# A change to a kernel

A Trainium2 kernel in raw Bass. Each change is traced through the code before it is run; then its result is given, and at the end why.

## The inputs

From the reference program:

~~~python
D_MODEL = 1024
BATCH = 1
SEQ = 512
DEPTH = 1
DEC_BATCH = 8
DEC_SEQ = 16
PAST_LEN = 128
CHUNK = 64
N_HEADS = 8
HEAD_DIM = 64
V_DIM = 2 * HEAD_DIM
QK_WIDTH = N_HEADS * 2 * HEAD_DIM
ATTN_WIDTH = N_HEADS * V_DIM
ATTN_SCALE = HEAD_DIM ** -0.5
Q_BLOCK = 128
C_CONV = D_MODEL
CONV_K = 31
SPLITS = [QK_WIDTH, 2 * QK_WIDTH, 2 * QK_WIDTH + ATTN_WIDTH, 2 * QK_WIDTH + ATTN_WIDTH + 2 * C_CONV]
W_IN_COLS = SPLITS[-1] + 2 * D_MODEL
PEER_HEADS = 8
N_KEYS = 128
N_EXPERTS = N_KEYS * N_KEYS
PEER_TOPK = 16
D_KEY = 256
D_KEY_HALF = D_KEY // 2
PEER_BLOCK = 128
EPS = 1e-6
NEG_INF = -1e30
kernel_name = "chunk_causal_diffattn_conformer_peer"
_drawn_inputs = setup_inputs
def setup_inputs(seed: int = 0) -> dict:
    key = jax.random.key(seed)
    ks = jax.random.split(key, 32)
    f32 = jnp.float32
    def nrm(k, shape, scale):
        return jax.random.normal(k, shape, f32) * scale
    L = DEPTH
    return {
        "x_prompt": nrm(ks[0], (BATCH, SEQ, D_MODEL), 1.0),
        "x_sample": nrm(ks[1], (DEC_BATCH, DEC_SEQ, D_MODEL), 1.0),
        "cache_k": nrm(ks[2], (L, DEC_BATCH, PAST_LEN, N_HEADS, 2, HEAD_DIM), 1.0),
        "cache_v": nrm(ks[3], (L, DEC_BATCH, PAST_LEN, N_HEADS, V_DIM), 1.0),
        "cache_conv": nrm(ks[4], (L, DEC_BATCH, CONV_K - 1, C_CONV), 1.0),
        "g_mix": 1.0 + nrm(ks[5], (L, D_MODEL), 0.02),
        "w_in": nrm(ks[6], (L, D_MODEL, W_IN_COLS), D_MODEL ** -0.5),
        "b_gate": nrm(ks[7], (L, 2 * D_MODEL), 0.01),
        "g_qn": 1.0 + nrm(ks[8], (L, HEAD_DIM), 0.02),
        "g_kn": 1.0 + nrm(ks[9], (L, HEAD_DIM), 0.02),
        "lam_q1": nrm(ks[10], (L, HEAD_DIM), 0.1),
        "lam_k1": nrm(ks[11], (L, HEAD_DIM), 0.1),
        "lam_q2": nrm(ks[12], (L, HEAD_DIM), 0.1),
        "lam_k2": nrm(ks[13], (L, HEAD_DIM), 0.1),
        "g_sub": 1.0 + nrm(ks[14], (L, V_DIM), 0.02),
        "w_attn_out": nrm(ks[15], (L, ATTN_WIDTH, D_MODEL), ATTN_WIDTH ** -0.5),
        "w_dw": nrm(ks[16], (L, CONV_K, 1, C_CONV), CONV_K ** -0.5),
        "b_dw": nrm(ks[17], (L, C_CONV), 0.01),
        "g_cln": 1.0 + nrm(ks[18], (L, C_CONV), 0.02),
        "b_cln": nrm(ks[19], (L, C_CONV), 0.01),
        "w_conv_out": nrm(ks[20], (L, C_CONV, D_MODEL), C_CONV ** -0.5),
        "w_out": nrm(ks[21], (L, D_MODEL, D_MODEL), D_MODEL ** -0.5),
        "g_ffn": 1.0 + nrm(ks[22], (L, D_MODEL), 0.02),
        "w_pq": nrm(ks[23], (L, D_MODEL, PEER_HEADS * D_KEY), D_MODEL ** -0.5),
        "sub_keys": nrm(ks[24], (L, PEER_HEADS, 2, N_KEYS, D_KEY_HALF), D_KEY_HALF ** -0.5),
        "expert_u": nrm(ks[25], (L, N_EXPERTS, D_MODEL), D_MODEL ** -0.5),
        "expert_v": nrm(ks[26], (L, N_EXPERTS, D_MODEL), PEER_HEADS ** -0.5),
    }
def setup_inputs(seed=0):
    import zlib
    import numpy as np
    out = dict(_drawn_inputs(seed))
    spreads = {}
    factors = {'b_gate': 6.527,
     'g_qn': 3.113,
     'lam_q1': 132.067,
     'g_sub': 37.352,
     'b_dw': 3.855,
     'g_cln': 43.871,
     'b_cln': 83.431,
     'lam_q2': 28.728,
     'g_ffn': 16.35,
     'lam_k2': 8.0}
    for name, (base, spread) in spreads.items():
        noise = np.random.default_rng([zlib.crc32(name.encode()), seed]).standard_normal(out[name].shape)
        drawn = base * np.exp(spread * noise) if base else spread * noise
        out[name] = __import__('jax').numpy.asarray(drawn.astype(out[name].dtype))
    for name, factor in factors.items():
        out[name] = (out[name] * factor).astype(out[name].dtype)
    return out
~~~

## The kernel

This version passes the check below. Parts that the changes do not touch are left out, as marked.

~~~python
import math
from contextlib import ExitStack
import concourse.bass as bass
from concourse import mybir
ALU = mybir.AluOpType
ACT = mybir.ActivationFunctionType
AX_X = mybir.AxisListType.X
F32 = mybir.dt.float32
U32 = mybir.dt.uint32
P = 128
D = 1024
DT = D // P
PROMPT = 512
TOK = 640
TILES = TOK // P
CHUNK = 64
HEADS = 8
DH = 64
STREAMS = 8
NEW = 16
PAST = 128
TAPS = 31
HIST = TAPS - 1
EPS = 1e-6
NEG = -1e30
SCALE = DH ** -0.5
LAMBDA_INIT = 0.8 - 0.6 * math.exp(-0.3 * 0)
PH = 8
TOPK = 16
NKEYS = 128
T_OF = (256, 256, STREAMS * NEW)
NT = (2, 2, 1)
FIRST_ROW = (0, 256, PROMPT)
FIRST_TILE = (0, 2, 4)
# ... lines 35 to 42 stand in the diff
AUX = 27
ROOTS = 18
# ... lines 45 to 51 stand in the diff
R_LAM, R_IOTA, R_GFFN = 0, 4 * DH, 4 * DH + TOPK
# ... lines 53 to 55 left out
def block_number(g, b):
    return BLOCKS * g + b
def emptied_by_act(b):
    return V <= b < MERGE or (MERGE <= b < OUT and b % 2 == 0) or b >= PQ
def emptied(n):
    kind = emptied_by_act(n % BLOCKS)
    return sum(emptied_by_act(b % BLOCKS) == kind for b in range(n + 1))
# ... lines 63 to 66 left out
def block_at(at):
    if at < FIRST_CACHE:
        return at
# ... lines 70 to 79 stand in the diff
    def did(self, instruction):
        self.n += 1
        instruction.then_inc(self.sem, 1)
    def settled(self):
        self.eng.wait_ge(self.sem, self.n)
    def restart(self):
        self.settled()
        self.eng.sem_clear(self.sem)
# ... lines 88 to 130 stand in the diff
        pay(8)
# ... lines 132 to 134 left out
        for i in range(8):
            diags(g, i)
            qk(g, i)
            pay(COST_QK[g] / 2)
# ... lines 139 to 150 stand in the diff
        if mark:
            mark(("attended", g), weave.i)
# ... lines 153 to 162 left out
        for i in range(4):
            out(g, i)
# ... lines 165 to 184 stand in the diff
    gather(GATHERS)
    gather(GATHERS + 1)
# ... lines 187 to 192 left out
ITEMS = GATHERS + TILES
FIRST_SLOTS = 8
# ... lines 195 to 201 stand in the diff
    slots, before = [], []
# ... lines 203 to 210 left out
        last[s] = m
# ... lines 212 to 215 left out
def encoder(nc, ctx, x, xT, wts, keys_d, cols_d, rows_d, consts_d, caches, hist, exp_uv,
            y_p, y_s, k_p, v_p, c_p, k_s, v_s, c_s):
    def sb(name, n):
        return ctx.enter_context(nc.sbuf_tensor(name, [P, n], F32))
    def sem(name):
        return ctx.enter_context(nc.semaphore(name))
    cols, rows_t, consts, lam, small = sb("cols", COLS), sb("rows", ROWS), sb("consts", 3 * P), sb("lam", 8), sb("small", 96)
    xn_r, qo_r, y_r = sb("xn", 2048), sb("qo", 2048), sb("y", 2048)
    u_r, tail = sb("u", DT * U_T), sb("tail", DT * HIST)
    kT_r, v_r = sb("kT", 4096), sb("v", 4096)
    w_r, key_r = sb("w", W_RING * 2048), sb("keys", 2 * 256)
# ... lines 227 to 236 stand in the diff
    xn, q_o, y = by_group(xn_r), by_group(qo_r), by_group(y_r)
# ... lines 238 to 240 left out
    kT = kT_r[:, :].rearrange("p (h t) -> p h t", h=HEADS)
# ... lines 242 to 248 left out
    u_s = us_r.rearrange("p (c s t) -> p c s t", c=DT, s=STREAMS)
# ... lines 250 to 257 left out
    res = [res_r[:, 16 * n:16 * n + 16].rearrange("p (j c) -> p j c", j=4) for n in range(IDX_RING)]
    idx = [idx_r[:, 16 * n:16 * n + 16].bitcast(U32) for n in range(IDX_RING)]
    wst = [wst_r[:, s * 128:(s + 1) * 128].rearrange("p (j t) -> p j t", j=4) for s in range(2)]
    probs = [work[:, s * 1024:(s + 1) * 1024].rearrange("p (m k) -> p m k", m=2) for s in range(2)]
    diffT = [work[:, 2048 + s * 512:2560 + s * 512] for s in range(2)]
# ... lines 263 to 276 stand in the diff
    ig = [rows_t[:, 32 + 32 * s:64 + 32 * s] for s in range(4)]
    iota16 = rows_t[:, R_IOTA:R_IOTA + TOPK]
    gffn = rows_t[:, R_GFFN:R_GFFN + D]
    diag = [work[:, P * n:P * (n + 1)] for n in range(DIAGS)]
# ... lines 281 to 283 left out
    mx, nmx, den, rden = [[small[:, 8 + 8 * k + 4 * s:10 + 8 * k + 4 * s] for s in range(2)] for k in range(4)]
# ... lines 285 to 290 left out
    col = lambda c: cols[:, c:c + 1]
    w_dw = cols[:, C_DW:C_DW + DT * TAPS].rearrange("p (c k) -> p c k", c=DT)
    eps = col(C_EPS)
# ... lines 294 to 304 stand in the diff
    hx_stored = [sem(f"hx_stored{n}") for n in range(TILES)]
    bd_zero, hist_zero, bd_ready, lam_sum, lam_exp, lam_ready = [sem(n) for n in (
        "bd_zero", "hist_zero", "bd_ready", "lam_sum", "lam_exp", "lam_ready")]
    blk_ps, blk_act, blk_dve = sem("blk_ps"), sem("blk_act"), sem("blk_dve")
    sq_ready, sq_used, aux_ps, aux_read, root_ready, rz_used = [sem(n) for n in ("sq_ready", "sq_used", "aux_ps", "aux_read", "root_ready", "rz_used")]
    xn_ready, gate_ready, tap, tail_kept, diag_made, diag_used, conv_ps, conv_added = [sem(n) for n in (
        "xn_ready", "gate_ready", "tap", "tail_kept", "diag_made", "diag_used", "conv_ps", "conv_added")]
    s_ps, s_max, s_exp, s_prob, s_pT, s_pTs, s_out, s_done = [sem("s_" + n) for n in (
        "logits", "max_ready", "exp_ready", "probs", "probsT_ps", "probsT", "out_ps", "out_done")]
    p_ps, p_max, p_exp, p_prob, p_pT, p_pTs, p_out, p_done, p_masked = [sem("p_" + n) for n in (
        "logits", "max_ready", "exp_ready", "probs", "probsT_ps", "probsT", "out_ps", "out_done", "masked")]
    s_masked = sem("s_masked")
    o_ready, y_cent, y_norm, y_ready, m_ready = [sem(n) for n in ("o_ready", "y_cent", "y_norm", "y_ready", "m_ready")]
    r_sq, r_ln, r_std, x2_ready, x2T_ps, x2T_done = [sem(n) for n in ("r_sq", "r_ln", "r_std", "x2_ready", "x2T_ps", "x2T_done")]
    sc_ready, best_ready, exp_ready, ig_ready, sp_ps, sp_done, idx_ready = [sem(n) for n in (
        "sc_ready", "best_ready", "gate_exp", "ig_ready", "sp_ps", "sp_done", "idx_ready")]
    dots, acted, diag_ready, v_used, y_done = [sem(n) for n in ("dots", "acted", "diag_ready", "v_used", "y_done")]
    dve_did = sem("dve_did")
    def tile_of(g, t):
        return FIRST_TILE[g] + t
    block = ctx.enter_context(nc.Block())
    @block.sync
    def _(sp):
# ... lines 328 to 347 left out
        for at in range(W_RING, LOADS):
# ... lines 349 to 356 left out
            g, b = divmod(n, BLOCKS)
            if b == 2:
# ... lines 359 to 365 stand in the diff
                sp.dma_start(h_t[g], x[FIRST_ROW[g]:FIRST_ROW[g] + T_OF[g], :].rearrange("(i p) n -> p i n", p=P)).then_inc(x_in, 16)
    @block.gpsimd
    def _(pool):
# ... lines 369 to 385 left out
        for i in range(GATHERS):
# ... lines 387 to 389 left out
            if q == H_AT:
                m = h_item(tile)
# ... lines 392 to 398 stand in the diff
            free(m)
# ... lines 400 to 407 left out
    def _(pe):
        pe.wait_ge(consts_in, 48)
        def begin(n):
            pe.wait_ge(w_landed[position(n) % W_RING], landed_count(position(n)))
            if n >= 3:
                pe.wait_ge(blk_act if emptied_by_act((n - 3) % BLOCKS) else blk_dve, emptied(n - 3))
        def by_channel(n, g, halves_of, first=False):
            T = T_OF[g]
            for part in range(2):
                for k in range(DT):
                    if first and part == 0:
                        pe.wait_ge(xn_ready, DT * g + k + 1)
                    last = nc.tensor.matmul(bank(n)[:, part * T:(part + 1) * T], wslot[position(n) % W_RING][:, k, part * P:(part + 1) * P],
                                            halves_of[part][:, k, :], start=(k == 0), stop=(k == DT - 1))
            last.then_inc(blk_ps, 1)
# ... lines 423 to 468 left out
        def attend_streams(k):
# ... lines 470 to 487 left out
            def turn(n):
# ... lines 489 to 491 left out
                nc.tensor.transpose(s_T[n % 2][:, 0:P], sp_probs[n % 2][:, 0:P], ident)
                nc.tensor.transpose(s_T[n % 2][:, P:2 * P], sp_probs[n % 2][:, P:2 * P], ident).then_inc(s_pT, 1)
# ... lines 494 to 504 stand in the diff
            if k < 16:
# ... lines 506 to 510 left out
        def attend_prompt(g, k):
            base = 16 * g
            def logits(n):
                h, t = divmod(n, 2)
                keys_n = (2 * g + t + 1) * P
                if n == 0:
# ... lines 517 to 535 stand in the diff
                tiles = 2 * g + t + 1
                pe.wait_ge(p_pTs, base + n + 1)
# ... lines 538 to 544 stand in the diff
                logits(k)
# ... lines 546 to 549 left out
        def attend(g, k):
# ... lines 551 to 556 left out
        def lnsum(g):
            a = AUX * g + 9
            if g == LIVE:
                pe.wait_ge(s_done, 16)
            aux_free(a)
            for j in range(DT):
                last = nc.tensor.matmul(aux(a)[:, 0:T_OF[g]], ones, y[g][:, j, :], start=(j == 0), stop=(j == DT - 1))
            last.then_inc(aux_ps, 1)
        def onorm(g, h):
            if h < HEADS:
                square_sum(AUX * g + 10 + h, SQUARES * g + 16 + h, T_OF[g], ones)
        def lnsq(g):
# ... lines 569 to 590 left out
        def rows(g):
            for t in range(NT[g]):
# ... lines 593 to 595 left out
                else:
                    pe.wait_ge(x2T_done, tile_of(g, t))
# ... lines 598 to 603 stand in the diff
            pe.wait_ge(blk_act, emptied(block_number(g, PQ + h)))
            aux_free(a)
            for t in range(NT[g]):
                for part in range(2):
# ... lines 608 to 624 stand in the diff
                pe.wait_ge(idx_ready, n)
# ... lines 626 to 632 stand in the diff
            if i % 4 != 1 or i < 4:
                return
            k = i // 4 - 1
            pe.wait_ge(diag_ready, k + 1)
            if k % 32 == 0 and k > 0:
                pe.wait_ge(y_done, k // 32)
            for s in range(2):
                for j in range(4):
                    last = nc.tensor.matmul(psum[32 * j:32 * j + 32, s, :], wst[k % 2][:, j, :], uv[SLOT[item_of(4 * k + j)]][:, D + s * 512:D + (s + 1) * 512],
                                            start=(k % 32 == 0), stop=(k % 32 == 31))
# ... lines 643 to 676 stand in the diff
        nc.scalar.activation(lam[:, 2:4], lam[:, 0:2], ACT.Exp).then_inc(lam_exp, 1)
        def square(s, src, n):
# ... lines 679 to 702 left out
        def glu(g, j):
            n = block_number(g, GLU + j)
            T = T_OF[g]
# ... lines 706 to 751 left out
        def attend_streams(k):
            if k < 16:
# ... lines 754 to 756 left out
                nc.scalar.activation(sp_probs[k % 2], s_lg[k % 2], ACT.Exp, bias=s_nmx[k % 2], scale=SCALE, accum_out=s_den[k % 2]).then_inc(s_exp, 1)
            if k >= 2:
                n = k - 2
                s, half = divmod(n, 2)
# ... lines 761 to 767 stand in the diff
            if k < 16:
                n = (2 * g + k % 2 + 1) * P
                act.wait_ge(p_max, base + k + 1)
# ... lines 771 to 790 stand in the diff
            else:
                attend_prompt(g, k)
        def lnsum(g):
# ... lines 794 to 807 left out
        def lnsq(g):
            T = T_OF[g]
# ... lines 810 to 816 left out
        def merge(g, j):
            n = block_number(g, MERGE + 2 * j)
            T = T_OF[g]
# ... lines 820 to 846 left out
        def query(g, h):
            n = block_number(g, PQ + h)
            T = T_OF[g]
            act.wait_ge(blk_ps, n + 1)
# ... lines 851 to 871 stand in the diff
                k = i // 4 - 1
                act.wait_ge(dots, 4 * k + 4)
                if k >= 2:
                    act.wait_ge(diag_ready, k - 1)
                nc.scalar.activation(a_act[k % 2], a_dot[k % 2], ACT.Gelu_apprx_tanh).then_inc(acted, 1)
            if q == 0 and tile < TILES:
                act.wait_ge(hx_stored[tile], 32)
                if tile >= 1:
                    act.wait_ge(dots, PER_TILE * tile)
                for a in range(4):
                    act.dma_start(xs[32 * a:32 * a + 32, :, :], hx[tile * P:(tile + 1) * P, D:2 * D].rearrange("(j t) n -> t j n", j=4)).then_inc(xs_in, 16)
# ... lines 883 to 903 stand in the diff
        did, settled = steps.did, steps.settled
# ... lines 905 to 920 left out
        def norm(g):
            T = T_OF[g]
# ... lines 923 to 932 left out
        def glu(g, j):
            n = block_number(g, GLU + j)
            T = T_OF[g]
# ... lines 936 to 947 left out
        def heads(g, i):
            n = block_number(g, QK + i)
            T = T_OF[g]
            r = root(g, 1 + i)
            if i == 0 and g >= 1:
                for tile in range(FIRST_TILE[g]):
                    dve.wait_ge(hx_stored[tile], 32)
            for part in range(2):
                h = 2 * (i % 4) + part
                if i < 4:
                    dst = q_o[g][:, h, :]
                elif g == LIVE:
                    dst = kT_s[:, h, :]
                else:
                    dst = kT[:, h, g * T:(g + 1) * T]
                last = nc.vector.scalar_tensor_tensor(dst, bank(n)[:, part * T:(part + 1) * T], col(C_GQ + i // 4), r[:, part * T:(part + 1) * T],
                                                      ALU.mult, ALU.mult)
                if part == 0:
                    did(last)
            last.then_inc(blk_dve, 1)
            dve.wait_ge(blk_dve, emptied(n))
# ... lines 969 to 1011 stand in the diff
# ... lines 1012 to 1022 left out
            if 1 <= k <= 16:
# ... lines 1024 to 1033 left out
                nc.vector.tensor_reduce(sT[n % 2].rearrange("p n h q -> p (n h) q"), s_T[n % 2].rearrange("p (h m q) -> p h q m", h=8, m=2),
                                        AX_X, ALU.add).then_inc(s_pTs, 1)
        def attend_prompt(g, k):
# ... lines 1037 to 1053 stand in the diff
                settled()
                nc.vector.scalar_tensor_tensor(probs[c % 2][:, 0, 0:n], probs[c % 2][:, 0, 0:n], rden[c % 2][:, 0:1], probs[c % 2][:, 1, 0:n],
                                               ALU.mult, ALU.add).then_inc(p_prob, 1)
        def attend(g, k):
# ... lines 1058 to 1078 left out
        def lnsq(g):
            T = T_OF[g]
# ... lines 1081 to 1086 left out
        def merge(g, j):
            n = block_number(g, MERGE + 2 * j + 1)
            T = T_OF[g]
# ... lines 1090 to 1106 left out
        def rows(g):
            for t in range(NT[g]):
                n = tile_of(g, t)
                dve.wait_ge(r_std, n + 1)
# ... lines 1111 to 1131 stand in the diff
                settled()
# ... lines 1133 to 1136 left out
                settled()
# ... lines 1138 to 1144 stand in the diff
                did(nc.vector.tensor_scalar(nb, bs[:, 0:1], -1.0, None, ALU.mult))
                settled()
# ... lines 1147 to 1153 stand in the diff
                settled()
# ... lines 1155 to 1166 left out
                if n >= 4:
                    dve.wait_ge(sp_ps, n - 3)
                did(nc.vector.tensor_scalar(ig[n % 4][:, 16:32], ex, er, None, ALU.mult))
# ... lines 1170 to 1185 stand in the diff
                settled()
                if k >= 2:
                    dve.wait_ge(v_used, k - 1)
                nc.vector.tensor_tensor(wst[k % 2], cols[:, None, C_I32:C_I32 + 32].to_broadcast([P, 4, 32]), w4[:, :, None].to_broadcast([P, 4, 32]),
                                        ALU.mult).then_inc(diag_ready, 1)
            if (q == 5 and tile >= 1) or i == GATHERS + 1:
                m = h_item(tile - 1)
                dve.wait_ge(v_used, 32 * tile)
                dve.wait_ge(uv_landed[SLOT[m]], landed_in_slot(m))
                both = uv[SLOT[m]][:, 0:D].rearrange("p (s n) -> p s n", s=2)
                nc.vector.tensor_tensor(both, both, acc, ALU.add).then_inc(y_done, 1)
            if i >= GATHERS:
                return
            if q == 0:
                dve.wait_ge(xs_in, 64 * (tile + 1))
            k, j = divmod(i, 4)
            if k >= 2 and j == 0:
                dve.wait_ge(acted, k - 1)
            m = item_of(i)
# ... lines 1205 to 1211 stand in the diff
def lay_out(inp):
# ... lines 1213 to 1267 left out
~~~

## The check

Each version is built for the chip and then run in the instruction-level simulator with its race detector on. The run must end, and the outputs must be finite and agree with the reference within bounds. A version can fail by a data race, a semaphore race, a deadlock, NaN or inf, wrong values, a read of memory that it has not written, or a refusal by the build. The simulator fills memory that was never written with NaN and refuses most reads of bytes that still belong to an earlier tile. The race detector takes semaphore waits and drains, with what follows from them, as order. Queue order serves between TensorE's matmuls and transposes, except in the row-tile case below; on another engine it does not order a compute instruction's write after an earlier compute instruction's read, whatever the distance. It also counts as data races, when nothing orders them, two engines on one PSUM bank and 32-partition quadrant, reads included; two matmuls from different row tiles of one tiling mode into one bank and quadrant; and two Pool instructions in which different Q7 cores both read or both write the same 16 partitions, the cores being counted from each operand's start partition. A wait on an engine's compute instruction covers its earlier compute instructions. Most reads of SBUF or PSUM bytes last written under another tensor's name are refused, padding included.

## Change 1, to the kernel above

~~~diff
--- before.py
+++ after.py
@@ -35,8 +35,7 @@
 GROUPS = 3
 LIVE = 2
 DVE_TAPS = (15, 7, 7)
-CONV_STEPS = 12
-DIAGS = 20
+DIAGS = 24
 GLU, QK, V, MERGE, OUT, PQ, BLOCKS = 0, 8, 16, 20, 36, 40, 48
 W_RING = 3
 SQUARES = 32
@@ -45,7 +44,8 @@
 RZ = 19
 GATHERS = TILES * PH * TOPK
 PER_TILE = PH * TOPK
-IDX_RING = 40
+IDX_RING = 4
+ROUTES = TILES * PH
 C_GMIX, C_BGATE, C_BDW, C_GCLN, C_BCLN, C_GSUB, C_GQ, C_M, C_NM, C_EPS = 0, 8, 24, 32, 40, 48, 49, 51, 52, 53
 C_I32, C_DW = 54, 86
 COLS = C_DW + DT * TAPS
@@ -70,10 +70,6 @@
     return at - STREAMS if at >= FIRST_CACHE + STREAMS else None
 def landed_count(at):
     return 16 * sum(2 if block_at(k) is not None and block_at(k) % BLOCKS >= PQ else 1 for k in range(at % W_RING, at + 1, W_RING))
-def spread_number(g, t, h):
-    return (2 * h + t, 16 + 2 * h + t, 32 + h)[g]
-def spread_of_tile(tile, h):
-    return (2 * h, 2 * h + 1, 16 + 2 * h, 17 + 2 * h, 32 + h)[tile]
 class Chain:
     def __init__(self, eng, sem):
         self.eng, self.sem, self.n = eng, sem, 0
@@ -88,43 +84,51 @@
         self.n = 0
 def chunks(g):
     return TAPS - DVE_TAPS[g]
-def conv_range(total, step):
-    return range(total * step // CONV_STEPS, total * (step + 1) // CONV_STEPS)
-def summed_in(g, j):
-    return next(s for s in range(CONV_STEPS) if DT * chunks(g) * (s + 1) // CONV_STEPS >= chunks(g) * (j + 1))
 def diags_before(g):
     return sum(DT * chunks(k) for k in range(g))
 def taps_before(g):
     return sum(DT * DVE_TAPS[k] for k in range(g))
 class Weave:
-    def __init__(self, gather):
-        self.gather, self.i, self.due, self.limit, self.held = gather, 0, 0.0, 0, 0
+    def __init__(self, gather, search):
+        self.gather, self.search = gather, search
+        self.i, self.due, self.held = 0, 0.0, 0
+        self.scored, self.route, self.piece = 0, 0, 0
+    def go_on(self):
+        while True:
+            if self.route < self.scored and self.i >= TOPK * (self.route - 2) + 3 * self.piece - 3:
+                self.search(self.route, self.piece)
+                self.piece += 1
+                if self.piece == PIECES:
+                    self.route, self.piece = self.route + 1, 0
+            elif self.i < min(int(self.due), TOPK * self.route):
+                if self.i == PER_TILE * (self.held + 1):
+                    self.held += 1
+                    self.due = self.i - HOLD
+                else:
+                    self.gather(self.i)
+                    self.i += 1
+            else:
+                return
     def pay(self, cost):
         self.due += cost * GATHERS_PER_US
-        while self.i < min(int(self.due), self.limit):
-            if self.i == PER_TILE * (self.held + 1):
-                self.held += 1
-                self.due = self.i - HOLD
-                return
-            self.gather(self.i)
-            self.i += 1
-        self.due = min(self.due, self.limit + 4.0)
+        self.go_on()
+        self.due = min(self.due, self.i + 4.0)
     def close(self):
         while self.i < GATHERS:
-            self.gather(self.i)
-            self.i += 1
-GATHERS_PER_US = 0.45
+            self.due = self.i + 1
+            self.go_on()
+GATHERS_PER_US = 0.42
 HOLD = 5
 COST_GLU = (7, 7, 5)
-COST_QK = (14, 14, 10)
+COST_QK = (17, 17, 12)
+COST_V = (7, 7, 5)
 COST_ATTEND = (5, 5, 4)
 COST_ONORM = (1.5, 1.5, 1)
 COST_MERGE = (14, 14, 9)
 COST_OUT = (7, 7, 4.5)
-COST_TOP = 2.4
-TOP_PARTS = 4
-def walk(norm, glu, diags, qk, values, attend, conv, lnsum, onorm, lnsq, merge, out, rows, query, fetch, top, spread, gather, mark=None):
-    weave = Weave(gather)
+PIECES = 6
+def walk(norm, glu, diags, qk, values, attend, conv, lnsum, onorm, lnsq, merge, out, rows, query, scores, search, gather, mark=None):
+    weave = Weave(gather, search)
     pay = weave.pay
     for g in range(GROUPS):
         norm(g)
@@ -139,12 +143,10 @@
             conv(g, i)
             pay(COST_QK[g] / 2)
         for i in range(4):
-            diags(g, 8 + i)
             values(g, i)
-            pay(COST_QK[g] / 2)
-            conv(g, 8 + i)
-            pay(COST_QK[g] / 2)
-        conv(g, CONV_STEPS)
+            if i == 0:
+                diags(g, DT)
+            pay(COST_V[g])
         for s in range(18 + (g != LIVE)):
             attend(g, s)
             pay(COST_ATTEND[g])
@@ -165,20 +167,13 @@
             pay(COST_OUT[g])
         rows(g)
         pay(6)
-        for it in range(PH + 2):
-            if 1 <= it <= PH:
-                fetch(g, it - 1)
-            if it < PH:
-                query(g, it)
-            if 1 <= it <= PH:
-                for t in range(NT[g]):
-                    for part in range(TOP_PARTS):
-                        top(g, t, it - 1, part)
-                        pay(COST_TOP)
-            if it >= 2:
-                for t in range(NT[g]):
-                    spread(g, t, it - 2)
-                weave.limit = PER_TILE * FIRST_TILE[g] + (TOPK * (it - 1) if it < PH + 1 else PER_TILE * NT[g])
+        for h in range(PH + 1):
+            if h < PH:
+                query(g, h)
+            if h >= 1:
+                scores(g, h - 1)
+                weave.scored = PH * FIRST_TILE[g] + (h if h < PH else PH * NT[g])
+            pay(COST_OUT[g])
         if mark:
             mark(("routed", g), weave.i)
     weave.close()
@@ -195,7 +190,7 @@
 def slot_plan():
     marks = {}
     skip = lambda *_: None
-    walk(*[skip] * 18, mark=lambda name, i: marks.__setitem__(name, i))
+    walk(*[skip] * 17, mark=lambda name, i: marks.__setitem__(name, i))
     grown = [(item_of(marks["attended", 1] + 9), 2), (item_of(marks["attended", LIVE] + 12), 2), (item_of(marks["routed", LIVE] + 12), 3)]
     last = {s: None for s in range(FIRST_SLOTS)}
     released = lambda m: m if m % (PER_TILE + 1) != H_AT else m + 16
@@ -227,10 +222,11 @@
     uv_r, xs4 = sb("uv", FIRST_SLOTS * 2048), sb("xs4", 4 * D)
     res_r, idx_r = sb("res", IDX_RING * 16), sb("idx", IDX_RING * 16)
     wst_r = sb("wst", 2 * 128)
-    work = sb("work", 3072)
+    work, srch = sb("work", 3072), sb("srch", 1200)
     sq_r, rz_r = sb("sq", 2 * 512), sb("rz", 2 * 512)
     psum = ctx.enter_context(nc.psum_tensor("psum", [P, 8, 512], F32))
     hx = nc.dram_tensor("hx", (TOK, 2 * D), F32).ap()
+    scs = nc.dram_tensor("scs", (PH, P, TILES, 2 * NKEYS), F32).ap()
     ident, ones, halves = consts[:, 0:P], consts[:, P:2 * P], consts[:, 2 * P:3 * P]
     by_group = lambda r: [r[:, 0:DT * T].rearrange("p (c t) -> p c t", c=DT) for T in T_OF]
     by_tile = lambda r: [r[:, 0:n * D].rearrange("p (i n) -> p i n", i=n) for n in NT]
@@ -263,14 +259,15 @@
     sp_probs = [work[:, s * 256:(s + 1) * 256] for s in range(2)]
     sT = [work[:, 512 + s * 128:640 + s * 128].rearrange("p (n h q) -> p n h q", n=2, h=4) for s in range(2)]
     qs = [work[:, s * 512:(s + 1) * 512] for s in range(2)]
-    sc = work[:, 1024:1536].rearrange("p (i m k) -> p i m k", i=2, m=2)
-    sr = [work[:, 1536 + k * P:1536 + (k + 1) * P] for k in range(2)]
-    cand, cand2 = work[:, 1792:2048], work[:, 2048:2304]
-    eq = [work[:, 2304 + 256 * k:2560 + 256 * k].rearrange("p (k a) -> p k a", k=TOPK) for k in range(2)]
-    tv = work[:, 2816:2848].rearrange("p (h a) -> p h a", h=2)
-    bs, ex = work[:, 2848:2864], work[:, 2864:2880]
-    ij = [work[:, 2880 + 16 * k:2896 + 16 * k] for k in range(2)]
-    words = work[:, 2912:2976].bitcast(U32)
+    sc_out = [work[:, 1024 + s * 512:1536 + s * 512] for s in range(2)]
+    sc = [srch[:, s * 256:(s + 1) * 256].rearrange("p (m k) -> p m k", m=2) for s in range(2)]
+    cand, cand2 = srch[:, 512:768], srch[:, 768:1024]
+    sr = [srch[:, 768 + k * P:768 + (k + 1) * P] for k in range(2)]
+    eq = [srch[:, 512 + 256 * k:768 + 256 * k].rearrange("p (k a) -> p k a", k=TOPK) for k in range(2)]
+    tv = srch[:, 1024:1056].rearrange("p (h a) -> p h a", h=2)
+    bs, ex = srch[:, 1056:1072], srch[:, 1072:1088]
+    ij = [srch[:, 1088 + 16 * k:1104 + 16 * k] for k in range(2)]
+    words = srch[:, 1120:1168].bitcast(U32)
     ti = words[:, 0:32].rearrange("p (h a) -> p h a", h=2)
     bj = words[:, 32:48]
     ab = [rows_t[:, 0:16].bitcast(U32), rows_t[:, 16:32].bitcast(U32)]
@@ -294,11 +291,14 @@
     acc = psum[:, 0:2, :]
     bank = lambda n: psum[:, 2 + n % 3, :]
     aux = lambda a: psum[:, 5 + (0 if 1 <= a % AUX <= 8 else a % 2), :]
-    conv_sum = [psum[:, b, :] for b in (6, 7)]
-    s_lg, s_T = [psum[:, b, 0:256] for b in (7, 5)], [psum[:, b, 0:256] for b in (2, 3)]
-    s_o = [psum[:, b, 0:64] for b in (4, 6)]
-    spread_ps = [psum[:, 7, 256 + 32 * s:288 + 32 * s].rearrange("p (j k c) -> p j k c", j=4, k=2) for s in range(2)]
+    conv_sum = psum[:, 6, :]
+    s_lg, s_T = [psum[:, b, 0:256] for b in (5, 6)], [psum[:, b, 0:256] for b in (2, 3)]
+    s_o = psum[:, 4, 0:64]
+    p_lg = lambda u: psum[:, 2 + u % 3, :]
+    p_T, p_o = psum[:, 5, :], psum[:, 6, :]
+    spread_ps = psum[:, 7, 0:32].rearrange("p (j k c) -> p j k c", j=4, k=2)
     consts_in, hist_in, xT_in, x_in, xs_in = [sem(n) for n in ("consts_in", "hist_in", "xT_in", "x_in", "xs_in")]
+    sc_stored, sc_landed = [[sem(f"{n}{s}") for s in range(2)] for n in ("sc_stored", "sc_landed")]
     w_landed = [sem(f"w_landed{s}") for s in range(W_RING)]
     uv_landed = [sem(f"uv_landed{s}") for s in range(SLOTS)]
     k_stored, v_stored, c_stored, y_stored = [sem(n) for n in ("k_stored", "v_stored", "c_stored", "y_stored")]
@@ -359,7 +359,7 @@
                 o = DT * sum(T_OF[:g])
                 sp.dma_start(xn_r[:, 0:DT * T_OF[g]], xT[:, o:o + DT * T_OF[g]]).then_inc(xT_in, 16)
             if b == 2 and g == LIVE:
-                sp.wait_ge(p_ps, 32)
+                sp.wait_ge(p_ps, 64)
                 sp.wait_ge(k_stored, 16)
                 sp.dma_start(us_r, hist).then_inc(hist_in, 16)
             if b == OUT + 2:
@@ -392,7 +392,7 @@
                 free(m)
                 pool.wait_ge(hx_stored[tile], 32)
                 pool.dma_start(uv[SLOT[m]][:, 0:D], hx[tile * P:(tile + 1) * P, 0:D]).then_inc(uv_landed[SLOT[m]], 16)
-            k = spread_of_tile(tile, h)
+            k = PH * tile + h
             m = item_of(i)
             if c == 0:
                 pool.wait_ge(idx_ready, k + 1)
@@ -494,11 +494,11 @@
             def weighted(n):
                 s, half = divmod(n, 2)
                 pe.wait_ge(s_pTs, n + 1)
-                if n >= 2:
-                    pe.wait_ge(s_done, n - 1)
+                if n >= 1:
+                    pe.wait_ge(s_done, n)
                 for k in range(4):
                     h = 4 * half + k
-                    out = s_o[n % 2][:, k * NEW:(k + 1) * NEW]
+                    out = s_o[:, k * NEW:(k + 1) * NEW]
                     nc.tensor.matmul(out, cv[(FIRST_CACHE + s) % W_RING][:, h, :], sT[n % 2][:, 0, k, :], start=True, stop=False)
                     last = nc.tensor.matmul(out, v_s_r[:, h * P:(h + 1) * P], sT[n % 2][:, 1, k, :], start=False, stop=True)
                 last.then_inc(s_out, 1)
@@ -517,19 +517,19 @@
                     pe.wait_ge(blk_dve, emptied(block_number(g, QK + 7)))
                     pe.wait_ge(blk_act, emptied(block_number(g, V + 3)))
                     pe.wait_ge(aux_read, AUX * g + 9)
-                if n >= 2:
-                    pe.wait_ge(p_exp, base + n - 1)
                 for j in range(2):
                     part = slice(j * DH, (j + 1) * DH)
-                    last = nc.tensor.matmul(psum[:, 2 + 2 * (n % 2) + j, 0:keys_n], q_o[g][part, h, t * P:(t + 1) * P], kT[part, h, 0:keys_n],
-                                            start=True, stop=True)
-                last.then_inc(p_ps, 1)
+                    q = q_o[g][part, h, t * P:(t + 1) * P]
+                    u = 2 * (base + n) + j
+                    if u >= 3:
+                        pe.wait_ge(p_exp, u - 2)
+                    nc.tensor.matmul(p_lg(u)[:, 0:keys_n], q, kT[part, h, 0:keys_n], start=True, stop=True).then_inc(p_ps, 1)
             def turn(n):
                 pe.wait_ge(p_prob, base + n + 1)
                 if n >= 1:
                     pe.wait_ge(p_pTs, base + n)
                 for c in range(2 * g + n % 2 + 1):
-                    last = nc.tensor.transpose(psum[:, 6, c * P:(c + 1) * P], probs[n % 2][:, 0, c * P:(c + 1) * P], ident)
+                    last = nc.tensor.transpose(p_T[:, c * P:(c + 1) * P], probs[n % 2][:, 0, c * P:(c + 1) * P], ident)
                 last.then_inc(p_pT, 1)
             def weighted(n):
                 h, t = divmod(n, 2)
@@ -538,7 +538,7 @@
                 if t == 0 and h >= 1:
                     pe.wait_ge(p_done, 8 * g + h)
                 for c in range(tiles):
-                    last = nc.tensor.matmul(psum[:, 7, t * P:(t + 1) * P], v[:, c, h * P:(h + 1) * P], diffT[n % 2][:, c * P:(c + 1) * P],
+                    last = nc.tensor.matmul(p_o[:, t * P:(t + 1) * P], v[:, c, h * P:(h + 1) * P], diffT[n % 2][:, c * P:(c + 1) * P],
                                             start=(c == 0), stop=(c == tiles - 1))
                 last.then_inc(p_out, 1)
             if k < 16:
@@ -598,6 +598,12 @@
                 for k in range(DT):
                     last = nc.tensor.transpose(psum[:, 5 + k // 4, (k % 4) * P:(k % 4 + 1) * P], x2[g][:, t, k * P:(k + 1) * P], ident)
                 last.then_inc(x2T_ps, 1)
+        def query(g, h):
+            n = block_number(g, PQ + h)
+            begin(n)
+            if h == 0:
+                pe.wait_ge(x2T_done, tile_of(g, NT[g] - 1) + 1)
+            by_channel(n, g, (xn[g], xn[g]))
         def scores(g, h):
             a = AUX * g + RZ + h
             T = T_OF[g]
@@ -608,17 +614,9 @@
                     last = nc.tensor.matmul(aux(a)[:, t * 256 + part * P:t * 256 + (part + 1) * P], qs[h % 2][:, part * T + t * P:part * T + (t + 1) * P],
                                             keys[h % 2][:, part * P:(part + 1) * P], start=True, stop=True)
             last.then_inc(aux_ps, 1)
-        def query(g, h):
-            n = block_number(g, PQ + h)
-            begin(n)
-            if h == 0:
-                pe.wait_ge(x2T_done, tile_of(g, NT[g] - 1) + 1)
-            by_channel(n, g, (xn[g], xn[g]))
-            scores(g, h)
-        def top(g, t, h, part):
-            pass
-        def spread(g, t, h):
-            n = spread_number(g, t, h)
+        def search(n, piece):
+            if piece != PIECES - 1:
+                return
             pe.wait_ge(ig_ready, n + 1)
             if n >= 1:
                 pe.wait_ge(sp_done, n)
@@ -626,7 +624,7 @@
             by_rank = ig[n % 4].rearrange("p (k c a) -> p a k c", k=2, c=4)
             for j in range(4):
                 for a in range(4):
-                    last = nc.tensor.matmul(spread_ps[n % 2][32 * a:32 * a + 32, j, :, :], ident[:, 32 * j:32 * j + 32], by_rank[:, a, :, :],
+                    last = nc.tensor.matmul(spread_ps[32 * a:32 * a + 32, j, :, :], ident[:, 32 * j:32 * j + 32], by_rank[:, a, :, :],
                                             start=True, stop=True)
             last.then_inc(sp_ps, 1)
         def gather(i):
@@ -643,34 +641,24 @@
             last.then_inc(v_used, 1)
         def diags(g, step):
             pass
-        def conv(g, step):
-            if step == CONV_STEPS:
-                return
+        def conv(g, j):
             T, M = T_OF[g], chunks(g)
-            if step == 0:
+            if j == 0:
                 if g == LIVE:
                     pe.wait_ge(hist_in, 16)
                 elif g == 0:
                     pe.wait_ge(hist_zero, 1)
-                if g > 0:
-                    pe.wait_ge(sp_done, 16 * g)
-                    pe.wait_ge(idx_ready, 16 * g)
-            for n in conv_range(DT * M, step):
-                j, m = divmod(n, M)
+            pe.wait_ge(blk_dve, emptied(block_number(g, GLU + j)))
+            if DT * g + j >= 1:
+                pe.wait_ge(conv_added, DT * g + j)
+            for m in range(M):
                 k = DVE_TAPS[g] + m
-                d = diags_before(g) + n
-                if m == 0:
-                    pe.wait_ge(blk_dve, emptied(block_number(g, GLU + j)))
-                    if DT * g + j >= 2:
-                        pe.wait_ge(conv_added, DT * g + j - 1)
+                d = diags_before(g) + M * j + m
                 pe.wait_ge(diag_made, d + 1)
                 src = u_s[:, j, :, k:k + NEW] if g == LIVE else u[:, j, k:k + T]
-                nc.tensor.matmul(conv_sum[j % 2][:, 0:T], diag[d % DIAGS], src, start=(m == 0), stop=(m == M - 1)).then_inc(diag_used, 1)
-                if m == M - 1:
-                    nc.tensor.matmul(conv_sum[j % 2][:, 511:512], ones, ones[:, 0:1], start=True, stop=True).then_inc(conv_ps, 1)
-        def fetch(g, h):
-            pass
-        walk(norm, glu, diags, qk, values, attend, conv, lnsum, onorm, lnsq, merge, out, rows, query, fetch, top, spread, gather)
+                nc.tensor.matmul(conv_sum[:, 0:T], diag[d % DIAGS], src, start=(m == 0), stop=(m == M - 1)).then_inc(diag_used, 1)
+            nc.tensor.matmul(conv_sum[:, 511:512], ones, ones[:, 0:1], start=True, stop=True).then_inc(conv_ps, 1)
+        walk(norm, glu, diags, qk, values, attend, conv, lnsum, onorm, lnsq, merge, out, rows, query, scores, search, gather)
     @block.scalar
     def _(act):
         act.wait_ge(lam_sum, 1)
@@ -761,7 +749,7 @@
                 act.wait_ge(s_out, n + 1)
                 if n == 0:
                     act.wait_ge(bd_ready, 2)
-                nc.scalar.activation(q_o[LIVE][:, 4 * half:4 * half + 4, NEW * s:NEW * (s + 1)], s_o[n % 2].rearrange("p (h q) -> p h q", h=4),
+                nc.scalar.activation(q_o[LIVE][:, 4 * half:4 * half + 4, NEW * s:NEW * (s + 1)], s_o.rearrange("p (h q) -> p h q", h=4),
                                      ACT.Copy).then_inc(s_done, 1)
         def attend_prompt(g, k):
             base = 16 * g
@@ -771,20 +759,19 @@
                 if k >= 2:
                     act.wait_ge(p_pT, base + k - 1)
                 for j in range(2):
-                    last = nc.scalar.activation(probs[k % 2][:, j, 0:n], psum[:, 2 + 2 * (k % 2) + j, 0:n], ACT.Exp,
-                                                bias=nmx[k % 2][:, j:j + 1], scale=SCALE, accum_out=den[k % 2][:, j:j + 1])
-                last.then_inc(p_exp, 1)
+                    nc.scalar.activation(probs[k % 2][:, j, 0:n], p_lg(2 * (base + k) + j)[:, 0:n], ACT.Exp,
+                                         bias=nmx[k % 2][:, j:j + 1], scale=SCALE, accum_out=den[k % 2][:, j:j + 1]).then_inc(p_exp, 1)
             if 2 <= k < 18:
                 c = k - 2
                 n = (2 * g + c % 2 + 1) * P
                 act.wait_ge(p_pT, base + c + 1)
                 if c >= 2:
                     act.wait_ge(p_out, base + c - 1)
-                nc.scalar.activation(diffT[c % 2][:, 0:n], psum[:, 6, 0:n], ACT.Copy).then_inc(p_pTs, 1)
+                nc.scalar.activation(diffT[c % 2][:, 0:n], p_T[:, 0:n], ACT.Copy).then_inc(p_pTs, 1)
             if k >= 4 and k % 2 == 0:
                 h = (k - 4) // 2
                 act.wait_ge(p_out, base + 2 * h + 2)
-                nc.scalar.activation(q_o[g][:, h, :], psum[:, 7, 0:256], ACT.Copy).then_inc(p_done, 1)
+                nc.scalar.activation(q_o[g][:, h, :], p_o[:, 0:256], ACT.Copy).then_inc(p_done, 1)
         def attend(g, k):
             if g == LIVE:
                 attend_streams(k)
@@ -851,21 +838,28 @@
             if h >= 2:
                 act.wait_ge(aux_ps, AUX * g + RZ + h - 1)
             nc.scalar.activation(qs[h % 2][:, 0:2 * T], bank(n)[:, 0:2 * T], ACT.Copy).then_inc(blk_act, 1)
-        def fetch(g, h):
+        def scores(g, h):
             a = AUX * g + RZ + h
+            n = 8 * g + h
             act.wait_ge(aux_ps, a + 1)
-            if h >= 1:
-                act.wait_ge(best_ready, spread_number(g, 0, h))
-            nc.scalar.activation(sc[:, 0:NT[g], :, :].rearrange("p i m k -> p (i m k)"), aux(a)[:, 0:NT[g] * 256], ACT.Copy).then_inc(sc_ready, 1)
-            act.wait_ge(sc_ready, 8 * g + h + 1)
+            if n >= 2:
+                act.wait_ge(sc_stored[n % 2], 16 * (n // 2))
+            nc.scalar.activation(sc_out[h % 2][:, 0:NT[g] * 256], aux(a)[:, 0:NT[g] * 256], ACT.Copy).then_inc(sc_ready, 1)
+            act.wait_ge(sc_ready, n + 1)
             act.sem_inc(aux_read, 1)
-        def top(g, t, h, part):
-            n = spread_number(g, t, h)
-            if part == 2:
+            act.dma_start(scs[h, :, FIRST_TILE[g]:FIRST_TILE[g] + NT[g], :], sc_out[h % 2][:, 0:NT[g] * 256].rearrange("p (t k) -> p t k", t=NT[g])
+                          ).then_inc(sc_stored[n % 2], 16)
+        def search(n, piece):
+            tile, h = divmod(n, PH)
+            if piece == 0:
+                stored = 8 * (tile // 2) + h
+                act.wait_ge(sc_stored[stored % 2], 16 * (stored // 2 + 1))
+                if n >= 2:
+                    act.wait_ge(best_ready, n - 1)
+                act.dma_start(sc[n % 2].rearrange("p m k -> p (m k)"), scs[h, :, tile, :]).then_inc(sc_landed[n % 2], 16)
+            elif piece == 3:
                 act.wait_ge(best_ready, n + 1)
                 nc.scalar.activation(ex, bs, ACT.Exp, bias=nb, accum_out=esum).then_inc(exp_ready, 1)
-        def spread(g, t, h):
-            pass
         def gather(i):
             tile, q = divmod(i, PER_TILE)
             if i % 4 == 0 and i > 0:
@@ -883,21 +877,23 @@
             if (q == 7 and tile >= 1) or i == GATHERS + 1:
                 act.wait_ge(y_done, tile)
                 act.dma_start(y_s if tile == TILES else y_p[(tile - 1) * P:tile * P, :], uv[SLOT[h_item(tile - 1)]][:, 0:D]).then_inc(y_stored, 16)
-        def diags(g, step):
-            if step == 0 and g > 0:
-                act.wait_ge(ig_ready, 16 * g)
-            for n in conv_range(DT * chunks(g), step):
-                j, m = divmod(n, chunks(g))
+        def diags(g, j):
+            if j == DT:
+                return
+            if j == 0 and g > 0:
+                for s in range(2):
+                    act.wait_ge(sc_stored[s], 64 * g)
+            for m in range(chunks(g)):
                 k = DVE_TAPS[g] + m
-                d = diags_before(g) + n
+                d = diags_before(g) + chunks(g) * j + m
                 if d >= DIAGS:
                     act.wait_ge(diag_used, d - DIAGS + 1)
                 nc.scalar.activation(diag[d % DIAGS], ident, ACT.Copy, scale=w_dw[:, j, k:k + 1]).then_inc(diag_made, 1)
-        def conv(g, step):
-            if step == CONV_STEPS and g == 1:
+        def conv(g, j):
+            if j == DT - 1 and g == 1:
                 act.wait_ge(tail_kept, 2)
                 act.dma_start(c_p, tail[:, :]).then_inc(c_stored, 16)
-        walk(norm, glu, diags, qk, values, attend, conv, lnsum, onorm, lnsq, merge, out, rows, query, fetch, top, spread, gather)
+        walk(norm, glu, diags, qk, values, attend, conv, lnsum, onorm, lnsq, merge, out, rows, query, scores, search, gather)
     @block.vector
     def _(dve):
         steps = Chain(dve, dve_did)
@@ -969,43 +965,33 @@
             settled()
             dve.sem_inc(rz_used, 1)
         def qk(g, i):
-            if i >= 1:
-                heads(g, i - 1)
+            pass
         def values(g, i):
             if i == 0:
                 heads(g, 7)
-        def diags(g, step):
-            pass
-        chunk_done = {}
-        def conv(g, step):
-            T, N = T_OF[g], DVE_TAPS[g]
-            def out_of(j):
-                return y[g][:, j, :].rearrange("p (s t) -> p s t", s=STREAMS) if g == LIVE else y[g][:, j, :]
-            if step == 0:
-                chunk_done["ops"] = taps_before(g)
-            if step < CONV_STEPS:
-                for n in conv_range(DT * N, step):
-                    j, k = divmod(n, N)
-                    src = u_s[:, j, :, k:k + NEW] if g == LIVE else u[:, j, k:k + T]
-                    dst = out_of(j)
-                    w = w_dw[:, j, k:k + 1]
-                    if k == 0:
-                        dve.wait_ge(blk_dve, emptied(block_number(g, GLU + j)))
-                        if j == 0:
-                            settled()
-                        nc.vector.tensor_scalar(dst, src, w, col(C_BDW + j), ALU.mult, ALU.add).then_inc(tap, 1)
-                    else:
-                        dve.wait_ge(tap, chunk_done[j])
-                        nc.vector.scalar_tensor_tensor(dst, src, w, dst, ALU.mult, ALU.add).then_inc(tap, 1)
-                    chunk_done["ops"] += 1
-                    chunk_done[j] = chunk_done["ops"]
-            for j in range(DT):
-                if summed_in(g, j) == step - 1:
-                    dve.wait_ge(conv_ps, DT * g + j + 1)
-                    dve.wait_ge(tap, chunk_done[j])
-                    nc.vector.tensor_tensor(y[g][:, j, :], y[g][:, j, :], conv_sum[j % 2][:, 0:T], ALU.add).then_inc(conv_added, 1)
-            if step == CONV_STEPS and g != LIVE:
+        def diags(g, j):
+            if j >= 1:
+                dve.wait_ge(conv_ps, DT * g + j)
+                dve.wait_ge(tap, taps_before(g) + DVE_TAPS[g] * j)
+                nc.vector.tensor_tensor(y[g][:, j - 1, :], y[g][:, j - 1, :], conv_sum[:, 0:T_OF[g]], ALU.add).then_inc(conv_added, 1)
+        def conv(g, j):
+            T = T_OF[g]
+            dst = y[g][:, j, :].rearrange("p (s t) -> p s t", s=STREAMS) if g == LIVE else y[g][:, j, :]
+            dve.wait_ge(blk_dve, emptied(block_number(g, GLU + j)))
+            if j == 0:
+                settled()
+            for k in range(DVE_TAPS[g]):
+                src = u_s[:, j, :, k:k + NEW] if g == LIVE else u[:, j, k:k + T]
+                w = w_dw[:, j, k:k + 1]
+                if k == 0:
+                    nc.vector.tensor_scalar(dst, src, w, col(C_BDW + j), ALU.mult, ALU.add).then_inc(tap, 1)
+                else:
+                    dve.wait_ge(tap, taps_before(g) + DVE_TAPS[g] * j + k)
+                    nc.vector.scalar_tensor_tensor(dst, src, w, dst, ALU.mult, ALU.add).then_inc(tap, 1)
+            if j == DT - 1 and g != LIVE:
                 nc.vector.tensor_copy(tails, u[:, :, 256:256 + HIST]).then_inc(tail_kept, 1)
+            if j >= 1:
+                heads(g, j - 1)
         def attend_streams(k):
             if k < 16:
                 s = k // 2
@@ -1037,17 +1023,20 @@
             base = 16 * g
             if k < 16:
                 n = (2 * g + k % 2 + 1) * P
-                b = 2 + 2 * (k % 2)
-                dve.wait_ge(p_ps, base + k + 1)
-                nc.vector.memset(psum[0:CHUNK, b:b + 2, n - CHUNK:n], NEG).then_inc(p_masked, 1)
-                dve.wait_ge(p_masked, base + k + 1)
-                did(nc.vector.reduce_max(mx[k % 2], psum[:, b:b + 2, 0:n], AX_X))
+                for j in range(2):
+                    u = 2 * (base + k) + j
+                    dve.wait_ge(p_ps, u + 1)
+                    nc.vector.memset(p_lg(u)[0:CHUNK, n - CHUNK:n], NEG).then_inc(p_masked, 1)
+                for j in range(2):
+                    u = 2 * (base + k) + j
+                    dve.wait_ge(p_masked, u + 1)
+                    did(nc.vector.reduce_max(mx[k % 2][:, j:j + 1], p_lg(u)[:, 0:n], AX_X))
                 settled()
                 nc.vector.tensor_scalar(nmx[k % 2], mx[k % 2], -SCALE, None, ALU.mult).then_inc(p_max, 1)
             if 1 <= k <= 16:
                 c = k - 1
                 n = (2 * g + c % 2 + 1) * P
-                dve.wait_ge(p_exp, base + c + 1)
+                dve.wait_ge(p_exp, 2 * (base + c) + 2)
                 did(nc.vector.reciprocal(rden[c % 2], den[c % 2]))
                 settled()
                 did(nc.vector.tensor_scalar(probs[c % 2][:, 1, 0:n], probs[c % 2][:, 1, 0:n], rden[c % 2][:, 1:2], minus_lam, ALU.mult, ALU.mult))
@@ -1111,21 +1100,19 @@
                 nc.vector.scalar_tensor_tensor(x2[g][:, t, :], h_t[g][:, t, :], rstd, gffn, ALU.mult, ALU.mult).then_inc(x2_ready, 1)
         def query(g, h):
             pass
-        def fetch(g, h):
+        def scores(g, h):
             pass
-        def top(g, t, h, part):
-            n = spread_number(g, t, h)
-            s = sc[:, t, :, :]
-            if part == 0:
-                if t == 0:
-                    dve.wait_ge(sc_ready, 8 * g + h + 1)
+        def search(n, piece):
+            s = sc[n % 2]
+            if piece == 1:
+                dve.wait_ge(sc_landed[n % 2], 16 * (n // 2 + 1))
                 for k in range(2):
                     did(nc.vector.max(tv[:, k, 0:8], s[:, k, :]))
                 settled()
                 for k in range(2):
                     did(nc.vector.max_index(ti[:, k, 0:8], tv[:, k, 0:8], s[:, k, :]))
                     did(nc.vector.match_replace(sr[k], tv[:, k, 0:8], s[:, k, :], NEG))
-            elif part == 1:
+            elif piece == 2:
                 settled()
                 for k in range(2):
                     did(nc.vector.max(tv[:, k, 8:16], sr[k]))
@@ -1138,7 +1125,7 @@
                 if n >= 1:
                     dve.wait_ge(exp_ready, n)
                 did(nc.vector.max(bs[:, 0:8], cand))
-            elif part == 2:
+            elif piece == 3:
                 settled()
                 did(nc.vector.max_index(bj[:, 0:8], bs[:, 0:8], cand))
                 did(nc.vector.match_replace(cand2, bs[:, 0:8], cand, NEG))
@@ -1147,7 +1134,7 @@
                 nc.vector.max(bs[:, 8:16], cand2).then_inc(best_ready, 1)
                 dve.wait_ge(best_ready, n + 1)
                 did(nc.vector.max_index(bj[:, 8:16], bs[:, 8:16], cand2))
-            else:
+            elif piece == 4:
                 settled()
                 did(nc.vector.tensor_scalar(ab[0], bj, 4, None, ALU.logical_shift_right))
                 did(nc.vector.tensor_scalar(ab[1], bj, TOPK - 1, None, ALU.bitwise_and))
@@ -1170,16 +1157,15 @@
                 did(nc.vector.scalar_tensor_tensor(ig[n % 4][:, 0:16], ij[0], float(NKEYS), ij[1], ALU.mult, ALU.add))
                 settled()
                 dve.sem_inc(ig_ready, 1)
-        def spread(g, t, h):
-            n = spread_number(g, t, h)
-            dve.wait_ge(sp_ps, n + 1)
-            nc.vector.tensor_copy(res[n % IDX_RING], spread_ps[n % 2][:, :, 1, :]).then_inc(sp_done, 1)
-            nc.vector.tensor_copy(idx[n % IDX_RING].rearrange("p (j c) -> p j c", j=4), spread_ps[n % 2][:, :, 0, :]).then_inc(idx_ready, 1)
+            elif piece == 5:
+                dve.wait_ge(sp_ps, n + 1)
+                nc.vector.tensor_copy(res[n % IDX_RING], spread_ps[:, :, 1, :]).then_inc(sp_done, 1)
+                nc.vector.tensor_copy(idx[n % IDX_RING].rearrange("p (j c) -> p j c", j=4), spread_ps[:, :, 0, :]).then_inc(idx_ready, 1)
         def gather(i):
             tile, q = divmod(i, PER_TILE)
             if i % 4 == 0 and i > 0:
                 k = i // 4 - 1
-                n = spread_of_tile(k // 32, k % 32 // 4)
+                n = k // 4
                 dve.wait_ge(acted, k + 1)
                 dve.wait_ge(sp_done, n + 1)
                 did(nc.vector.tensor_tensor(w4, a_act[k % 2], res[n % IDX_RING][:, :, k % 4], ALU.mult))
@@ -1205,7 +1191,7 @@
             dve.wait_ge(uv_landed[SLOT[m]], landed_in_slot(m))
             row = uv[SLOT[m]][:, 0:D]
             nc.vector.tensor_tensor_reduce(row, row, xs[:, j, :], 1.0, 0.0, ALU.mult, ALU.add, a_dot[k % 2][:, j:j + 1]).then_inc(dots, 1)
-        walk(norm, glu, diags, qk, values, attend, conv, lnsum, onorm, lnsq, merge, out, rows, query, fetch, top, spread, gather)
+        walk(norm, glu, diags, qk, values, attend, conv, lnsum, onorm, lnsq, merge, out, rows, query, scores, search, gather)
 def program(nc, *args):
     with ExitStack() as ctx:
         encoder(nc, ctx, *args)
~~~

### Trace

1. The diff, in order.
 - Constants: `DIAGS` 20 to 24, `IDX_RING` 40 to 4. `spread_number` and `CONV_STEPS` go.
 - `Weave` also places `search(n, piece)`, six pieces per route. `walk` runs 8 conv steps, then `diags(g, DT)` after `values(g, 0)`, then `query`/`scores`.
 - SBUF: new `srch` (1200 words). DRAM: new `scs`. `sc_out` sits in `work` 1024:2048.
 - PSUM: `conv_sum` 6; `s_lg` 5, 6; `s_o` 4; `p_lg` 2, 3, 4; `p_T` 5; `p_o` 6; `spread_ps` 7.
 - Semaphores `sc_stored`, `sc_landed` are new. `p_ps`, `p_masked`, `p_exp` count twice per turn.
 - PE, ACT and DVE bodies of attention, conv, scores and search follow.

2. Space. In words: 334+1296+384+8+96+6144+8U_T+240+8192+6144+512+16384+4096+64+64+256+3072+1200+1024+1024. `ROWS` is taken as ending at `R_GFFN + D`, and `U_T` (left out) as 286. That gives 52822 words, 211288 bytes, against about 208 KiB. Growth is 1200 - 2·36·16 = 48 words. Nothing points to a refusal.

3. Weave. Can a gather precede its search? `self.i < min(int(self.due), TOPK * self.route)` keeps item i below 16·route, so route i//16 is finished. Search n piece 5 needs i >= 16n-20. At the end, route 39 piece 5 needs i >= 604, reachable with the cap 624. `close` cannot stall: at i = 16·route every piece is allowed.

4. `IDX_RING` 4. Does `idx[n % 4]` get overwritten while Pool still uses n-4? Items of n-4 end at 16n-49. DVE has executed `dve.wait_ge(uv_landed[SLOT[m]], landed_in_slot(m))` through item 16n-21. The last `w4` read of that `res` slot is at i = 16n-48, with a `settled()` after it. Closed.

5. Score round trip. Store n waits `sc_stored[n % 2] >= 16 * (n // 2)`, so one store per semaphore is in flight. For n=2 that is 16, for n=23 it is 176. Search for tile 3, h=5 has stored=13 and waits for 112 on semaphore 1, exactly store 13. The load into `sc[n % 2]` waits `best_ready >= n-1`, after the last score read of n-2. `scs` is read only after its completion semaphore, the order that the Trainium skill's DMA page requires for dependent DMAs.

6. Bank 7. With one spread buffer, does PE overwrite before the idx copy? `pe.wait_ge(sp_done, n)` is followed by `pe.wait_ge(idx_ready, n)`, which covers both reads of n-1. Closed. In piece 5 the PE waits `ig_ready` from piece 4, and DVE waits `sp_ps`, so no cycle arises.

7. Diags. `chunks` are 16, 24, 24. For g=1, j=0, m=23, d=151 waits `diag_used >= 128`, all of group 0. For j=1, m=23 it waits 152, all of conv(1,0), which precedes it in the walk. For g=1 the `work` reuse waits for 64 on each `sc_stored`, four stores each. `qs` is covered by ACT's `aux_ps` wait. Other users of `work` 2560:3072 in the lines left out cannot be checked.

8. Conv in bank 6. PE conv(g,j) waits `conv_added >= 8g+j`, raised by DVE in diags(g,j), after PE conv(g,j-1). The last add is in diags(g,8), after `heads(g, 7)`, so `blk_dve` for QK+7 does not cover it. Does the first `p_o` write collide? weighted(0) waits `p_pTs`, which follows `p_prob` from DVE, issued after that add. A wait on DVE's instruction covers its earlier ones, so this closes. The stream waits before `s_lg[1]` are in lines left out.

9. Prompt logits. u=3 waits `p_exp >= 1`, the read of u=0. For g=1, n=0, u=32 waits 30, the read of u=29 in the same bank. The last, u=63, waits 61. ACT's exponential waits `p_max`, after DVE's reductions. DVE waits `2 * (base + c) + 2`. SP's `p_ps` 64 equals 2·16·2. logits(k) j=1 needs only exponential k-1 j=0, earlier in the walk. Counts agree.

10. Bank 6 after prompt attention. `p_o` moved from bank 7 to bank 6. For g=0 the last `weighted(15)` writes `p_o[:, 128:256]` and raises `p_out` to 16. ACT at k=18 then does
 `act.wait_ge(p_out, base + 2 * h + 2)` with h=7 and
 `nc.scalar.activation(q_o[g][:, h, :], p_o[:, 0:256], ACT.Copy).then_inc(p_done, 1)`, raising `p_done` to 8.
 Which PE instruction next writes bank 6, and does it wait for 8?

11. `lnsum(0)` has a = 9. `aux` gives bank 5 only for 1 <= a % 27 <= 8; for 9 it gives 5 + 9 % 2 = 6. It writes `aux(a)[:, 0:256]` on all partitions, the bytes of `p_o`. Its printed waits are `s_done` for `LIVE` only, and `aux_free(a)`.
 PE's printed `p_done` wait, `pe.wait_ge(p_done, 8 * g + h)` at t=0, reaches 7 at weighted(14), which covers head 6 only.
 Can `aux_free(9)` help? Its body is left out. By its name and use it waits on `aux_read`; reads of aux 0 to 8 are done before logits(0) through `pe.wait_ge(aux_read, AUX * g + 9)`. Read 10 is that of aux 9 itself, so no `aux_read` value that can be awaited includes the `p_o` copy.

12. Could something between them order it? In group 0 `weave.scored` is 0, so no gather or search brings a wait. Squares for `onorm` come at aux 10 and up, after 9 in the one `aux_ps` count, so their `sq_ready` wait is too late. The call lines of `lnsum` and two or so lines in PE's `attend` are left out; the former layout had `p_o` in bank 7, which no aux used, and gave no visible need for a `p_done` 8 wait there.
 In the former layout bank 6 held the transposes, whose reads `p_pTs` already covered. The move removes that cover.
 The Trainium skill's PSUM page says that a TensorE write together with a ScalarE read on one bank and quadrant is a collision, with no arbitration. Here the bytes are the same as well.

13. Other groups. `lnsum(1)` has a = 36, bank 5, holding `p_T`, whose reads are covered by `p_pTs`. Aux 37 in bank 6 should follow ACT's squares and so its `p_o` copies. `lnsum(2)` has a = 63, bank 6, where `s_done` 16 covers `s_lg[1]`. Only group 0 is exposed. Stream `s_o` in bank 4 waits `s_done >= n`, one buffer, correct.

14. Weighing. Search, ring, score traffic and logits close on printed waits. What remains is PE's `lnsum(0)` writing bank 6 with no printed wait for ACT's last `p_o` read. It is a missing order whatever the timing. The doubt is a wait in unseen lines, and any aliasing of search scalars in `small`. The forecast is a data race on PSUM bank 6.

Verdict before the run: it fails with a data race (chance of passing: 27 in 100).

### Result

The version failed with a data race.

~~~text
PsumBankConflict: PSUM bank conflict (core 0): Activation READ(psum) and the earlier PE WRITE(psum) both use PSUM bank 6, partitions 0-31, and nothing orders them: the earlier instruction is PE instruction #561 and engine Activation is only synchronized with PE instructions through #553.
Prior Instruction I-3893 :  PE Matmult out=[dt.float32@psum_set+3072:[[4096, 128], [1, 256]]] in=[dt.float32@y_set+1792:[[2048, 128], [1, 256]], dt.float32@consts_set+128:[[384, 128], [1, 128]]] start_tensor_calc=False stop_tensor_calc=True tile_size=(128, 128) tile_position=(0, 0)  update:S[aux_ps]++1
Current Instruction I-10603 : ACT Activation wait:S[p_out_ps]>=16 out=[dt.float32@qo_set+1792:[[2048, 128], [1, 256]]] in=[dt.float32@psum_set+3072:[[4096, 128], [1, 256]], 0, 1, 0] func=ActivationFunctionType.Copy  update:S[p_out_done]++1
~~~

## Trying a fix

Steps 10 and 11 hold: `psum_set+3072` is bank 6, PE #561 is `lnsum(0)`'s last matmul (`y_set+1792`, j=7), and I-10603 is ACT's head-7 copy into `qo_set+1792`, synchronized only through #553. PE must await that copy before `lnsum`.

~~~diff
--- before.py
+++ after.py
@@ -559,4 +559,6 @@
             if g == LIVE:
                 pe.wait_ge(s_done, 16)
+            else:
+                pe.wait_ge(p_done, 8 * (g + 1))
             aux_free(a)
             for j in range(DT):
~~~

`p_done` reaches 8 and 16 at ACT's turn 18 of groups 0 and 1, after copies whose `p_out` increments PE issued earlier, so the wait closes the reuse of bank 6 without a cycle. It also covers aux 37 in group 1. No space or increment changes. The remaining risk is a second fault hidden behind this early one, in search, diags or the stream banks, where some waits are left out. Chance of passing: 77 in 100.

The patched version passed the check.

The pass confirms that the missing order was the fault and that the wait closes no cycle; the patched version was not run on a chip. In group 0 the wait cures it. In group 1 `lnsum` writes bank 5, so the wait for 16 protects only the later aux 37 in bank 6, and no run tested whether that was needed.

## Why change 1 failed

The rule is that two engines on one PSUM bank and quadrant need an order between them; the check states it, and the Trainium skill's PSUM page gives it for the chip. Before the change `p_o` sat in bank 7, which no aux used, and bank 6 held the transposes, whose last read `pe.wait_ge(p_pTs, base + n + 1)` covered. A chip could be harmed too, depending on timing: an unarbitrated collision, or head 7 overwritten by the layer-norm sum.

The trace in hindsight. Steps 10 and 11 decided it. Three slips stand beside them. Step 11 says that `aux` gives bank 5 "only for 1 <= a % 27 <= 8"; every other even a gives bank 5 too, as step 13 uses for a = 36, and bank 6 for a = 9 stands. Also in step 11, the wait for 7 "covers head 6 only"; it covers heads 0 to 6. Step 12 has "two or so lines in PE's `attend`" left out; six are, 551 to 556.

The space sum in step 2 recounts to 211288 bytes but rests on an assumed `U_T`. Steps 7, 8, 12 and 13 lean on left-out lines. The first result settles the main doubt: no unseen wait, `aux_free` included, orders the copy before `lnsum(0)`. The patched version keeps the space, score traffic, ring and stream banks, so those doubts close for the simulator. Group 1 without the added wait was not run past the first fault. The trace named no second fault, and none showed.

To carry over. When a change moves a PSUM buffer to another bank, find the users of that bank just before and just after it in every group, evaluating any parity formula by hand. Where two engines share a quadrant of the bank, check that an order, by a direct wait or through a chain of waits, puts the moved buffer's first write after the earlier user's last access, and the next user's first access after the moved buffer's last access. An order after the former tenant's last read is not enough.
